# A change to a kernel

A Trainium2 kernel in Tile. Each change is traced through the code before it is run; then its result is given, and at the end why.

## The inputs

From the reference program:

~~~python
D_MODEL = 1024
BATCH = 1
SEQ = 1024
DEPTH = 2
GRID_W = 64
CTX_LEN = 256
NORM_EPS = 1e-6
NA_HEADS = 4
NA_HEAD_DIM = 64
NA_ROWS = 8
NA_COLS = 16
NA_QCOLS = 16
NA_KCOLS = NA_QCOLS + NA_COLS
NA_WIDTH = NA_HEADS * NA_HEAD_DIM
DF_HEADS = 4
DF_HEAD_DIM = 32
DF_WIDTH = DF_HEADS * 2 * DF_HEAD_DIM
DF_Q_BLOCK = 128
ROPE_BASE = 10000.0
SSM_HEADS = 8
SSM_HEAD_DIM = 64
SSM_D_INNER = SSM_HEADS * SSM_HEAD_DIM
SSM_GROUPS = 2
SSM_STATE = 128
SSM_CONV = 5
SSM_CHUNK = 128
SSM_CONV_DIM = SSM_D_INNER + 2 * SSM_GROUPS * SSM_STATE
D_MIX = NA_WIDTH + DF_WIDTH + SSM_D_INNER
IN_SPLITS = (NA_WIDTH, NA_WIDTH, NA_WIDTH, DF_WIDTH, DF_WIDTH, DF_WIDTH, SSM_D_INNER, SSM_CONV_DIM, 2 * SSM_HEADS)
IN_COLS = sum(IN_SPLITS)
D_FF = 2816
FFN_CONV = 3
kernel_name = 'hymba_style_na_diff_ssd_block'
~~~

The reference program's inputs, by name, type and shape:

~~~text
x: float32 [1, 1024, 1024]
c: float32 [1, 1024]
ctx: float32 [1, 256, 1024]
c_ctx: float32 [1024]
w_ada: float32 [2, 1024, 6144]
b_ada: float32 [2, 6144]
g_mix: float32 [2, 1024]
g_ffn: float32 [2, 1024]
w_in: float32 [2, 1024, 3088]
na_q_gain: float32 [2, 64]
na_k_gain: float32 [2, 64]
na_rpb: float32 [2, 4, 15, 31]
df_q_gain: float32 [2, 32]
df_k_gain: float32 [2, 32]
df_lambda: float32 [2, 4, 32]
df_subln: float32 [2, 64]
ssm_conv_w: float32 [2, 5, 1024]
ssm_conv_b: float32 [2, 1024]
ssm_dt_bias: float32 [2, 2, 8]
ssm_a_log: float32 [2, 2, 8]
ssm_d: float32 [2, 8]
ssm_norm: float32 [2, 512]
w_out: float32 [2, 1024, 1024]
ffn_w_up: float32 [2, 1024, 5632]
ffn_conv_w: float32 [2, 3, 2816]
ffn_conv_b: float32 [2, 2816]
ffn_w_down: float32 [2, 2816, 1024]
~~~

## The kernel

This version passes the check below. Parts that the changes do not touch are left out, as marked.

~~~python
from contextlib import ExitStack
from itertools import chain
import math
import numpy as np
import concourse.bass as bass
import concourse.tile as tile
from concourse import mybir
from concourse._compat import with_exitstack
F32 = mybir.dt.float32
F32R = mybir.dt.float32r
ACTF = mybir.ActivationFunctionType
ALU = mybir.AluOpType
AX = mybir.AxisListType
# ... lines 14 to 16 left out
KT = 8
SEQ = 1024
CTX = 256
T = SEQ + CTX
NL = 2
GRID_W = 64
# ... lines 23 to 25 left out
EB = 5
MARK = lambda *a: None
V_CW = 0
# ... lines 29 to 42 left out
C_ID = 0
C_ONE = 128
C_BD32 = 256
C_BD64 = 384
C_ROPE = 512
C_PI = 640
C_SE = 768
C_PE = 896
C_SI = 1024
# ... lines 52 to 62 left out
def hybrid_kernel(ctx, tc, xin, cc, w_ada, bada, gmf, w_in, w_dt, w_out, w_up, w_dn, vec, cst, rope, nab, out):
    nc = tc.nc
    V, S, G, PE, SP = nc.vector, nc.scalar, nc.gpsimd, nc.tensor, nc.sync
# ... lines 66 to 71 left out
    def act(**kw):
        ins = S.activation(**kw)
        f = kw["func"]
        if f == ACTF.Silu:
            last_silu[0] = ins
            if last_exp[0] is not None:
                tc.add_manual_dep(ins.ins, last_exp[0].ins.name, nosync, reason="table")
        elif f in (ACTF.Exp, ACTF.Ln) and anchor[0] is not None:
            tc.add_manual_dep(ins.ins, anchor[0].ins.name, nosync, reason="table")
            cur_exp[0] = ins
        return ins
# ... lines 83 to 88 left out
    w_p = ctx.enter_context(tc.tile_pool(name="w", bufs=3))
    mm_p = ctx.enter_context(tc.tile_pool(name="mm", bufs=3, space=PSUM))
    ps_p = ctx.enter_context(tc.tile_pool(name="ps", bufs=1, space=PSUM))
    dr = ctx.enter_context(tc.tile_pool(name="dr", bufs=1, space=DRAM))
    def phase(name):
        return tc.tile_pool(name=name, bufs=1, reuse_waits="tile")
    cs = const.tile([128, NCST], F32, name="cs")
    SP.dma_start(out=cs, in_=cst)
    vc = const.tile([128, NL, NV], F32, name="vc")
    SP.dma_start(out=vc, in_=vec)
    ccs = const.tile([128, KT, 2], F32, name="ccs")
    SP.dma_start(out=ccs, in_=cc)
    bad = const.tile([128, NL, 48], F32, name="bad")
    SP.dma_start(out=bad, in_=bada)
    gm = const.tile([128, NL, 2, KT], F32, name="gm")
    SP.dma_start(out=gm, in_=gmf)
    epst = const.tile([128, 1], F32, name="epst")
    V.memset(epst, EPS)
    def C(off, n=128, p=128):
        return cs[0:p, off:off + n]
    def vcol(l, off, n=1):
        return vc[:, l, off:off + n]
    ident = C(C_ID)
# ... lines 112 to 114 left out
    V.tensor_copy(out=sil4[:, :, 0:2], in_=sil)
    V.tensor_tensor(out=sil4[:, :, 2:4], in0=sil, in1=sil4[:, :, 0:2].bitcast(F32), op=ALU.subtract)
# ... lines 117 to 123 left out
    def open_h(nm):
        hp[0] = ExitStack()
        hp[1] = hp[0].enter_context(tc.tile_pool(name=nm, bufs=1, side="right", reuse_waits="tile"))
    def close_h():
        hp[0].close()
    def new_h(ci=None):
        h_p = hp[1]
        for i, (_, n) in enumerate(ALLC):
# ... lines 132 to 136 left out
        ci = t0 // 512
        o = t0 - ALLC[ci][0]
        return hx[k][ci][:, o:o + n]
    def load_raw(src, pool=None):
        w = (pool or w_p).tile([128, 1024], F32, tag="wr", name="wr", bufs=6 if pool else 2)
        SP.dma_start(out=w, in_=src)
        return w
    def load_w(src, eng=None):
        wr = load_raw(src)
        wh = w_p.tile([128, 1024], F32R, tag="wH", name="wH")
        wl = w_p.tile([128, 1024], F32R, tag="wL", name="wL")
        S.copy(out=wh, in_=wr)
        (eng or G).tensor_tensor(out=wl, in0=wr, in1=wh.bitcast(F32), op=ALU.subtract)
        return wh, wl
    def mmt(n=512):
        return mm_p.tile([128, 512], F32, tag="mm", name="mm")
    def pst(tag, bufs):
        return ps_p.tile([128, 512], F32, tag=tag, name=tag, bufs=bufs)
    def split(out_h, out_l, src, eng=None):
        S.copy(out=out_h, in_=src)
        (eng or V).tensor_tensor(out=out_l, in0=src, in1=out_h.bitcast(F32), op=ALU.subtract)
# ... lines 158 to 177 left out
        V.tensor_copy(out=row[0:nr], in_=pa[0:nr, :])
        SP.dma_start(out=ad[0:nr], in_=row[0:nr])
        mrow = const.tile([4, 512], F32, tag="arow", name="mrow").rearrange("p (r c) -> p r c", r=4)
        SP.dma_start(out=mrow[:, 0:nr], in_=ad[0:nr].rearrange("r (k c) -> k r c", k=4))
        pm = pst("t", 2)
# ... lines 183 to 186 left out
        ks = slice(4 * e, 4 * e + 4)
        V.tensor_tensor(out=mods[l][:, s, ks].rearrange("p k r -> p r k"),
                        in0=pm[:, 0:8].rearrange("p (r k) -> p r k", r=2),
                        in1=bad[:, l, s * 8 + 4 * e:s * 8 + 4 * e + 4].unsqueeze(1).to_broadcast([128, 2, 4]),
                        op=ALU.add)
# ... lines 192 to 203 left out
        for _ in range(n):
            next(side[0], None)
    def side_finish():
        for _ in side[0]:
            pass
    def norm_temps(pool):
        tl = lambda nm, n=512: pool.tile([128, n], F32, name=nm)
# ... lines 211 to 222 left out
        c0, n = ALLC[ci]
        w = 1 if c0 >= SEQ else 0
        acc = tmp["acc"][ci][:, :n]
        pm = pst("t", 2)
# ... lines 227 to 238 left out
    def rstd(out, ps, scale, v, t=None):
        act(out=v, in_=ps, func=ACTF.Identity, scale=scale, bias=epst)
        act(out=out, in_=v, func=ACTF.Ln)
        act(out=out, in_=out, func=ACTF.Exp, scale=-0.5)
        if t is not None:
            act(out=t, in_=out, func=ACTF.Square)
            V.scalar_tensor_tensor(out=v, in0=t, scalar=-0.5, in1=v, op0=ALU.mult, op1=ALU.mult)
        else:
            V.scalar_tensor_tensor(out=v, in0=out, scalar=-0.5, in1=v, op0=ALU.mult, op1=ALU.mult)
            V.tensor_tensor(out=v, in0=v, in1=out, op=ALU.mult)
        V.scalar_tensor_tensor(out=out, in0=v, scalar=1.5, in1=out, op0=ALU.add, op1=ALU.mult)
# ... lines 250 to 260 left out
        for c0, n in chunks:
# ... lines 262 to 264 left out
        for c0, n in chunks:
# ... lines 266 to 281 left out
    qkd = [dr.tile([2, 2, 2, 128, T], F32, name=f"qkd{l}") for l in range(NL)]
    nqd = [dr.tile([2, 2, 2, 128, T], F32, name=f"nqd{l}") for l in range(NL)]
    nvd = [dr.tile([T, 256], F32, name=f"nvd{l}") for l in range(NL)]
    ydd = [dr.tile([8, 2, 128, T], F32, name=f"ydd{l}") for l in range(NL)]
# ... lines 286 to 288 left out
    xd = dr.tile([KT, 128, SEQ], F32, name="xd")
    def dfproj(l, dfv, qchunks, lam, gq, gnq, sub, lam_init):
        NT = 10
        with phase(f"dp_{l}") as p:
# ... lines 293 to 307 left out
            def dfqk(iq, b):
                gain = gq if iq == 0 else vcol(l, V_DFK)
                def ev(ps, c0, n):
# ... lines 311 to 323 left out
                    oh, ol = tl("qoh", 2, F32R), tl("qol", 2, F32R)
# ... lines 325 to 336 left out
    def mixer(l):
        full = l == 0
        qchunks = ALLC if full else MAINC
        NT = 10
        ph = ExitStack()
        keep = ph.enter_context(phase(f"keep{l}"))
        dts = keep.tile([128, NT, 16], F32, name="dts")
        la = keep.tile([128, NT, 16], F32, name="la")
        ecs = keep.tile([128, NT, 16], F32, name="ecs")
        lam = keep.tile([128, 1], F32, name="lam")
        gq = keep.tile([128, 1], F32, name="gq")
        gnq = keep.tile([128, 1], F32, name="gnq")
        sub = keep.tile([128, 1], F32, name="sub")
        lam_init = 0.8 - 0.6 * math.exp(-0.3 * l)
        with phase(f"m1_{l}") as p:
            pads = []
            for i in range(2):
                pd = p.tile([128, 1288], F32, name=f"pad{i}")
# ... lines 355 to 357 left out
            def xbc_ev(b):
                pd = pads[b % 2]
# ... lines 360 to 363 left out
            def xbc_conv(b):
                pd = pads[b % 2]
                a = p.tile([128, 1284], F32, tag="cacc", name="cacc", bufs=2)
                cw = V_CW + 5 * b
# ... lines 368 to 387 left out
        da = ExitStack()
        dfv = da.enter_context(phase(f"dfv{l}")).tile([128, NT, 256], F32, name="dfv")
        with phase(f"sw{l}") as sp:
          dte = sp.tile([128, NT, 16], F32, name="dte")
          tot = sp.tile([128, NT, 16], F32, name="tot")
          with phase(f"dtp{l}") as p:
# ... lines 394 to 410 left out
            sm = lambda nm: p.tile([128, NT, 16], F32, name=nm)
# ... lines 412 to 432 left out
            for dst, mf, mb in ((dte, C_SE, C_PE), (ecs, C_PI, C_SI), (tot, C_ONE, None)):
                pm = pst("t", 2)
                PE.matmul(pm[:, 0:160], C(mf), lam2, start=True, stop=True)
                v = pm[:, 0:160].rearrange("p (t c) -> p t c", t=NT)
                if mb is None:
                    act(out=dst, in_=v, func=ACTF.Exp)
                else:
                    act(out=dst[:, :, 0:8], in_=v[:, :, 0:8], func=ACTF.Exp)
                    pm2 = pst("t", 2)
                    PE.matmul(pm2[:, 0:160], C(mb), lam2, start=True, stop=True)
                    v2 = pm2[:, 0:160].rearrange("p (t c) -> p t c", t=NT)
                    act(out=dst[:, :, 8:16], in_=v2[:, :, 8:16], func=ACTF.Exp)
            V.tensor_tensor(out=dte, in0=dte, in1=dts, op=ALU.mult)
          if True:
            p = sp
            MARK(nc, f'sweep{l}')
            ssd_states(l, p, dte, tot, full)
            MARK(nc, f'z{l}')
            silu_tables()
            def zblk(b):
                def ev(ps, c0, n):
                    z = p.tile([128, 512], F32, tag="z", name="z", bufs=2)
                    act(out=z[:, :n], in_=ps, func=ACTF.Silu)
                    SP.dma_start(out=zd[l][b, :, c0:c0 + n], in_=z[:, :n])
                proj(w_in[l, B_Z + b], qchunks, ev)
            for b in range(4):
                zblk(b)
# ... lines 460 to 555 stand in the diff
                V.scalar_tensor_tensor(out=qs, in0=ps, scalar=gain, in1=sq, op0=ALU.mult, op1=ALU.mult)
                if iq == 0 and c0 < SEQ:
                    ohv = oh.rearrange("p (j r c) -> p r j c", j=4, r=8)
                    olv = ol.rearrange("p (j r c) -> p r j c", j=4, r=8)
                    qv = qs.rearrange("p (r j c) -> p r j c", j=4, r=8)
                else:
                    ohv, olv, qv = oh, ol, qs
                S.copy(out=ohv, in_=qv)
                G.tensor_tensor(out=olv, in0=qv, in1=ohv.bitcast(F32), op=ALU.subtract)
                SP.dma_start(out=nqd[l][iq, b, 0, :, c0:c0 + n], in_=oh.bitcast(F32))
                SP.dma_start(out=nqd[l][iq, b, 1, :, c0:c0 + n], in_=ol.bitcast(F32))
            proj(w_in[l, (B_NAQ, B_NAK)[iq] + b], ALLC if iq else qchunks, ev)
        MARK(nc, f'naproj{l}')
        for b in range(2):
            naqk(1, b)
            naqk(0, b)
        def evn(ps, t):
            nv = np_.tile([128, 256], F32, tag="nv", name="nv", bufs=1)
            S.copy(out=nv, in_=ps)
# ... lines 575 to 585 stand in the diff
                for j, (g, n) in enumerate(streams):
                    while done[j] * total <= i * n and done[j] <= n:
                        done[j] += 1
                        if next(g, "end") == "end":
                            done[j] = n + 1
            for g, _ in streams:
                for _ in g:
                    pass
        da.close()
# ... lines 595 to 597 left out
    def bc8(a, c, d):
        return a[:, c, 8 * d:8 * d + 8].unsqueeze(2).to_broadcast([128, 8, 64])
    def ssd_states(l, p, dte, tot, full):
        order = [8, 9] + list(range(8))
        prev = None
        for i, c in enumerate(order):
            ux = p.tile([128, 6, 128], F32, tag="ux", name="ux", bufs=2)
            SP.dma_start(out=ux, in_=ud[l][0:6, :, c * 128:(c + 1) * 128].rearrange("b p t -> p b t"))
            xt = p.tile([128, 512], F32, tag="xt", name="xt", bufs=2)
            bt = p.tile([128, 256], F32, tag="bt", name="bt", bufs=2)
            tp = pst("t", 2)
# ... lines 609 to 613 left out
            tp = pst("t", 2)
# ... lines 615 to 617 left out
            for d in range(2):
# ... lines 619 to 626 left out
                if d == 1:
                    sb = p.tile([128, 512], F32, tag="sb", name="sb", bufs=2)
# ... lines 629 to 641 left out
        for c in range(9, 0, -1):
            sb = p.tile([128, 512], F32, tag="sb", name="sb", bufs=2)
            SP.dma_start(out=sb, in_=std[l][c])
            if prev is not None:
                nxt = p.tile([128, 512], F32, tag="pf", name="pf", bufs=2)
                G.tensor_tensor(out=v8(nxt), in0=v8(prev), in1=bc8(tot, c, 1), op=ALU.mult)
                G.tensor_tensor(out=nxt, in0=nxt, in1=sb, op=ALU.add)
            else:
                nxt = sb
            prev = nxt
            if c - 1 < 8 or full:
                SP.dma_start(out=pvd[l][1, c - 1], in_=nxt)
    def ssd_out(l, p, c, dts, la, ecs):
        def v4(a):
            return a.rearrange("p (h d) -> p h d", h=4)
# ... lines 657 to 662 left out
        ux = p.tile([128, 8, 128], F32, tag="ux", name="ux", bufs=2)
        SP.dma_start(out=ux, in_=ud[l][:, :, t0:t0 + 128].rearrange("b p t -> p b t"))
        xt = p.tile([128, 512], F32, tag="xt", name="xt", bufs=2)
        SP.dma_start(out=xt, in_=xtd[l][c])
        pv = {}
        for d in dirs:
            pv[d] = p.tile([128, 512], F32, tag=f"pv{d}", name="pv", bufs=1)
            SP.dma_start(out=pv[d], in_=pvd[l][d, c])
        xd = []
        for d in range(2):
            t = p.tile([128, 512], F32, tag=f"xd{d}", name="xd", bufs=1)
            G.tensor_tensor(out=v8(t), in0=v8(xt), in1=bc8(dts, c, d), op=ALU.mult)
            xd.append(t)
        pcb = mmt()
        for g in range(2):
            PE.matmul(pcb[:, g * 128:(g + 1) * 128], ux[:, 4 + g], ux[:, 6 + g], start=True, stop=True)
        cbm = []
        for nm, mk in (("cbu", C_PI), ("cbl", C_SI)):
            t = p.tile([128, 2, 128], F32, tag=nm, name=nm, bufs=1)
            V.tensor_tensor(out=t, in0=pcb[:, 0:256].rearrange("p (g i) -> p g i", g=2),
                            in1=C(mk).unsqueeze(1).to_broadcast([128, 2, 128]), op=ALU.mult)
            cbm.append(t)
        Ms = []
        for g in range(2):
            pd = mmt()
            for hh in range(4):
                h = 4 * g + hh
                mf = p.tile([128, 128], F32, tag="mf", name="mf", bufs=6)
                G.tensor_scalar(out=mf, in0=C(C_SE), scalar1=la[:, c, h:h + 1], scalar2=1.0, op0=ALU.mult,
                                op1=ALU.mult)
                PE.matmul(pd[:, hh * 128:(hh + 1) * 128], mf, C(C_PI), start=True, stop=False)
                mb = p.tile([128, 128], F32, tag="mf", name="mb", bufs=6)
                G.tensor_scalar(out=mb, in0=C(C_PE), scalar1=la[:, c, 8 + h:9 + h], scalar2=1.0, op0=ALU.mult,
                                op1=ALU.mult)
                PE.matmul(pd[:, hh * 128:(hh + 1) * 128], mb, C(C_SI), start=False, stop=True)
            mm_ = p.tile([128, 2, 4, 128], F32, tag="M", name="M", bufs=2)
            act(out=mm_[:, 1], in_=v4(pd), func=ACTF.Exp)
            for d in range(2):
                V.tensor_tensor(out=mm_[:, d], in0=mm_[:, 1],
                                in1=cbm[d][:, g].unsqueeze(1).to_broadcast([128, 4, 128]), op=ALU.mult)
            Ms.append(mm_)
        offs = []
        for d in dirs:
            po = mmt()
            for g in range(2):
                PE.matmul(po[:, g * 256:(g + 1) * 256], ux[:, 6 + g], pv[d][:, g * 256:(g + 1) * 256],
                          start=True, stop=True)
            yo = p.tile([128, 512], F32, tag=f"yo{d}", name="yo", bufs=1)
            V.tensor_tensor(out=v8(yo), in0=v8(po), in1=bc8(ecs, c, d), op=ALU.mult)
# ... lines 712 to 717 stand in the diff
                      start=True, stop=False)
            for d in range(2):
                for e in range(2):
                    h = 2 * q + e
                    PE.matmul(py[64 * e:64 * e + 64, q * 128:(q + 1) * 128], xd[d][:, h * 64:(h + 1) * 64],
                              Ms[h // 4][:, d, h % 4], start=False, stop=(d == 1))
        y = p.tile([128, 4, 128], F32, tag="y", name="y", bufs=1)
        zt = p.tile([128, 4, 128], F32, tag="zt", name="zt", bufs=1)
        SP.dma_start(out=zt, in_=zd[l][:, :, t0:t0 + 128].rearrange("b p t -> p b t"))
        for q in range(4):
            V.scalar_tensor_tensor(out=y[:, q], in0=ux[:, q], scalar=vcol(l, V_DSK + q),
                                   in1=py[:, q * 128:(q + 1) * 128], op0=ALU.mult, op1=ALU.add)
        V.tensor_tensor(out=y, in0=y, in1=zt, op=ALU.mult)
        act(out=zt, in_=y, func=ACTF.Square)
        pm = mmt()
        for q in range(4):
            PE.matmul(pm[:, 0:128], C(C_ONE), zt[:, q], start=(q == 0), stop=(q == 3))
        rs = p.tile([128, 128], F32, tag="yrs", name="yrs", bufs=1)
        rv = p.tile([128, 128], F32, tag="yrv", name="yrv", bufs=1)
        rstd(rs, pm[:, 0:128], 1.0 / 512, rv, zt[:, 0])
        for q in range(4):
            V.scalar_tensor_tensor(out=y[:, q], in0=y[:, q], scalar=vcol(l, V_SN + q), in1=rs,
                                   op0=ALU.mult, op1=ALU.mult)
        oh = zt.bitcast(F32R)
        S.copy(out=oh, in_=y)
        G.tensor_tensor(out=y, in0=y, in1=zt, op=ALU.subtract)
# ... lines 744 to 762 stand in the diff
                kk = p.tile([128, T], F32R, tag=f"nk{e}", name="nk")
                for j in range(2):
# ... lines 765 to 849 stand in the diff
        last = l == NL - 1
        with phase(f"ffn{l}") as p:
            pads = [p.tile([128, 1284], F32, name=f"fpad{i}") for i in range(2)]
            for pad in pads:
                for a, b in ((0, 1), (1025, 1027), (1283, 1284)):
                    G.memset(pad[:, a:b], 0.0)
            W = 1282 if full else 1024
            def gate_ev(f):
                pad = pads[f % 2]
                def ev(ps, c0, n):
                    o = 1 + c0 if c0 < SEQ else 1027
                    S.copy(out=pad[:, o:o + n], in_=ps)
                return ev
            def up(f, gate_done=False):
# ... lines 864 to 868 left out
                V.tensor_scalar(out=a[:, :W], in0=pad[:, 0:W], scalar1=vcol(l, fw), scalar2=vcol(l, V_FB + f),
                                op0=ALU.mult, op1=ALU.add)
# ... lines 871 to 886 left out
            def down(f0, hid, fin):
                tmp = None
                if fin and not last:
                    e0 = p.tile([128, T], F32R, tag="gh", name="gh", bufs=3).bitcast(F32)
                    e1 = p.tile([128, T], F32R, tag="gl", name="gl", bufs=3).bitcast(F32)
                    fa = p.tile([128, 1282], F32, tag="fa", name="fa", bufs=1)
                    tmp = dict(acc=[pads[0][:, 0:512], pads[0][:, 512:1024], pads[1][:, 0:256]],
                               sq=[pads[1][:, 256:768], pads[1][:, 768:1280]], rv=fa[:, 0:512],
# ... lines 895 to 899 left out
                for o, (c0, n) in steps:
# ... lines 901 to 913 left out
                    elif fin:
                        ci = c0 // 512
# ... lines 916 to 940 left out
        for ci, (c0, n) in enumerate(chunks):
# ... lines 942 to 964 left out
        for _ in ada_stream(0, range(2), False, p):
            pass
        for c0, n in ALLC[1:]:
# ... lines 968 to 971 left out
        for ci, (c0, n) in enumerate(ALLC):
            for k in range(KT):
                norm_sq(tmp, ci, k, x0[k][:, c0:c0 + n])
        for ci in range(3):
# ... lines 976 to 1017 left out
    rows, wr = 16, 8
# ... lines 1019 to 1048 left out
    naq, nak, nav, dfq, dfk, dfv, sz, xbc, sdt = np.split(g['w_in'], cuts, -1)
# ... lines 1050 to 1062 left out
    for off, nm, n in ((V_NAQ, 'na_q_gain', 64), (V_NAK, 'na_k_gain', 64), (V_DFQ, 'df_q_gain', 32),
                       (V_DFK, 'df_k_gain', 32), (V_SUB, 'df_subln', 64)):
# ... lines 1065 to 1076 left out
def kernel(**inputs):
# ... lines 1078 to 1083 left out
    for name in _INS:
        a = np.ascontiguousarray(lay[name])
        arrays[f"in_{name}_dram"] = a
        args.append(nc.dram_tensor(f"in_{name}_dram", a.shape, mybir.dt.from_np(a.dtype), kind="ExternalInput").ap())
    for i, (shape, dtype) in enumerate(_OUTS):
        dt = mybir.dt.from_np(np.dtype(dtype))
        args.append(nc.dram_tensor(f"out_{i}_dram", shape, dt, kind="ExternalOutput").ap())
# ... lines 1091 to 1094 left out
~~~

## The check

Each version is built for the chip and then run in the instruction-level simulator with its race detector on. The run must end, and the outputs must be finite and agree with the reference within bounds. A version can fail by a data race, a semaphore race, a deadlock, NaN or inf, wrong values, a read of memory that it has not written, or a refusal by the build. The simulator fills memory that was never written with NaN and refuses most reads of bytes that still belong to an earlier tile. Tile gives a tile its slot at its first write; tiles of one tag take their slots in the order in which the code first writes them, while other ready work may be reordered; a deadlock over slots is found when the kernel is built. The race detector takes semaphore waits and drains, with what follows from them, as order. Queue order serves between TensorE's matmuls and transposes, except in the row-tile case below; on another engine it does not order a compute instruction's write after an earlier compute instruction's read, whatever the distance. It also counts as data races, when nothing orders them, two engines on one PSUM bank and 32-partition quadrant, reads included; two matmuls from different row tiles of one tiling mode into one bank and quadrant; and two Pool instructions in which different Q7 cores both read or both write the same 16 partitions, the cores being counted from each operand's start partition. A wait on an engine's compute instruction covers its earlier compute instructions. Most reads of SBUF or PSUM bytes last written under another tensor's name are refused, padding included.

## Change 1, to the kernel above

~~~diff
--- before.py
+++ after.py
@@ -460,96 +460,16 @@
                 side_step(2 if l == 0 else 1)
             exp_tables()
             dfproj(l, dfv, qchunks, lam, gq, gnq, sub, lam_init)
-        p = da.enter_context(phase(f"da_{l}"))
-        def df_pair(b):
-            ks = p.tile([128, 4, T], F32R, tag="ks", name="ks")
-            for j in range(4):
-                SP.dma_start(out=ks[32 * j:32 * j + 32].bitcast(F32),
-                             in_=qkd[l][1, b, j // 2].rearrange("(m d) t -> d m t", m=4))
-            groups = [(0, 4), (4, 4)] + ([(8, 2)] if full else [])
-            for g0, gn in groups:
-                po = pst("o", 1)
-                for qi in range(gn):
-                    qt = g0 + qi
-                    qst = p.tile([128, 4, 128], F32R, tag="qst", name="qst", bufs=2)
-                    for j in range(4):
-                        SP.dma_start(out=qst[32 * j:32 * j + 32].bitcast(F32),
-                                     in_=qkd[l][0, b, j % 2, :, qt * 128:qt * 128 + 128]
-                                     .rearrange("(m d) t -> d m t", m=4))
-                    k0, nk = (0, T) if qt < 8 else (SEQ, CTX)
-                    kch = [(c, min(512, nk - c)) for c in range(0, nk, 512)]
-                    ats = []
-                    for hh in range(2):
-                        es = []
-                        sums = p.tile([128, 2], F32, tag="sums", name="sums", bufs=4)
-                        for m in range(2):
-                            mi = hh * 2 + m
-                            e = p.tile([128, T], F32, tag="e", name="e", bufs=EB)
-                            mx = p.tile([128, 4], F32, tag="mx", name="mx", bufs=4)
-                            for ci, (c, n) in enumerate(kch):
-                                s_ = pst("s", 2)[:, :n]
-                                PE.matmul(s_, qst[:, mi],
-                                          ks[:, mi, k0 + c:k0 + c + n], start=True, stop=True)
-                                V.tensor_scalar(out=e[:, c:c + n], in0=s_, scalar1=1.0, scalar2=None,
-                                                op0=ALU.mult, op1=ALU.max, accum_out=mx[:, ci:ci + 1])
-                            nm = p.tile([128, 1], F32, tag="nm", name="nm", bufs=4)
-                            V.tensor_reduce(out=nm, in_=mx[:, 0:len(kch)], axis=AX.X, op=ALU.max, negate=True)
-                            act(out=e[:, 0:nk], in_=e[:, 0:nk], func=ACTF.Exp, bias=nm,
-                                         accum_out=sums[:, m:m + 1])
-                            es.append(e)
-                        V.reciprocal(out=sums, in_=sums)
-                        r1 = p.tile([128, 1], F32, tag="r1", name="r1", bufs=4)
-                        V.tensor_tensor(out=r1, in0=sums[:, 1:2], in1=lam, op=ALU.mult)
-                        G.tensor_scalar(out=es[1][:, 0:nk], in0=es[1][:, 0:nk], scalar1=r1, scalar2=1.0,
-                                        op0=ALU.mult, op1=ALU.mult)
-                        V.scalar_tensor_tensor(out=es[0][:, 0:nk], in0=es[0][:, 0:nk], scalar=sums[:, 0:1],
-                                               in1=es[1][:, 0:nk], op0=ALU.mult, op1=ALU.subtract)
-                        ac = []
-                        for c, n in kch:
-                            at = p.tile([128, n], F32, tag=f"at{n}", name="at", bufs=n // 128)
-                            tp = pst("t", 2)
-                            for i in range(n // 128):
-                                PE.transpose(tp[:, i * 128:(i + 1) * 128],
-                                             es[0][:, c + i * 128:c + (i + 1) * 128], ident)
-                            S.copy(out=at[:, :n], in_=tp[:, :n])
-                            ac.append(at)
-                        ats.append(ac)
-                    nkt = nk // 128
-                    for kt in range(nkt):
-                        for hh in range(2):
-                            hd = 2 * b + hh
-                            PE.matmul(po[64 * hh:64 * hh + 64, qi * 128:(qi + 1) * 128],
-                                      dfv[:, k0 // 128 + kt, hd * 64:(hd + 1) * 64],
-                                      ats[hh][kt // 4][:, (kt % 4) * 128:(kt % 4 + 1) * 128],
-                                      start=(kt == 0), stop=(kt == nkt - 1))
-                    if qi < gn - 1:
-                        yield
-                n = gn * 128
-                c0 = g0 * 128
-                tl = lambda nm, dt=F32: p.tile([128, 512], dt, tag=nm, name=nm, bufs=1)[:, :n]
-                sq, oh = tl("dsq"), tl("doh", F32R)
-                act(out=sq, in_=po[:, :n], func=ACTF.Square)
-                pm = pst("t", 2)[:, :n]
-                PE.matmul(pm, C(C_BD64), sq, start=True, stop=True)
-                rstd(sq, pm, 1.0 / 64, oh.bitcast(F32))
-                V.scalar_tensor_tensor(out=sq, in0=po[:, :n], scalar=sub, in1=sq, op0=ALU.mult, op1=ALU.mult)
-                split(oh, sq, sq, G)
-                SP.dma_start(out=ydd[l][2 + b, 0, :, c0:c0 + n], in_=oh.bitcast(F32))
-                SP.dma_start(out=ydd[l][2 + b, 1, :, c0:c0 + n], in_=sq)
-                yield
-        MARK(nc, f'dfatt{l}')
-        for _ in df_pair(0):
-            pass
         npx = ExitStack()
         np_ = npx.enter_context(phase(f"np_{l}"))
         def naqk(iq, b):
             gain = gnq if iq == 0 else vcol(l, V_NAK)
             def ev(ps, c0, n):
-                tl = lambda nm, dt=F32, bufs=1: np_.tile([128, 512], dt, tag=nm, name=nm, bufs=bufs)[:, :n]
+                tl = lambda nm, dt=F32, bufs=2: np_.tile([128, 512], dt, tag=nm, name=nm, bufs=bufs)[:, :n]
                 qs, ol = tl("aqs"), tl("aqsq", F32R)
                 sq = ol.bitcast(F32)
                 act(out=sq, in_=ps, func=ACTF.Square)
-                pm = mmt()[:, :n]
+                pm = pst("t", 2)[:, :n]
                 PE.matmul(pm, C(C_BD64), sq, start=True, stop=True)
                 oh = tl("aoh", F32R)
                 rstd(sq, pm, 1.0 / 64, oh.bitcast(F32))
@@ -575,11 +495,113 @@
             SP.dma_start(out=nvd[l][t * 128:(t + 1) * 128, :], in_=nv)
         proj_tm([w_in[l, B_NAV], w_in[l, B_NAV + 1]], range(NT), evn)
         npx.close()
+        p = da.enter_context(phase(f"da_{l}"))
+        def df_stream():
+            ks = {}
+            units = [(b, qt, hh) for b in range(2) for qt in range(10 if full else 8) for hh in range(2)]
+            held = {}
+            qst = {}
+            po = {}
+            def load_k(b):
+                t = p.tile([128, 4, T], F32R, tag="ks", name="ks")
+                for j in range(4):
+                    SP.dma_start(out=t[32 * j:32 * j + 32].bitcast(F32),
+                                 in_=qkd[l][1, b, j // 2].rearrange("(m d) t -> d m t", m=4))
+                ks[b] = t
+            def load_q(b, qt):
+                t = p.tile([128, 4, 128], F32R, tag="qst", name="qst", bufs=2)
+                for j in range(4):
+                    SP.dma_start(out=t[32 * j:32 * j + 32].bitcast(F32),
+                                 in_=qkd[l][0, b, j % 2, :, qt * 128:qt * 128 + 128]
+                                 .rearrange("(m d) t -> d m t", m=4))
+                qst[b, qt] = t
+            def keys(qt):
+                k0, nk = (0, T) if qt < 8 else (SEQ, CTX)
+                return k0, nk, [(c, min(512, nk - c)) for c in range(0, nk, 512)]
+            def scores(b, qt, hh):
+                if b not in ks:
+                    load_k(b)
+                if (b, qt) not in qst:
+                    load_q(b, qt)
+                k0, nk, kch = keys(qt)
+                es = []
+                sums = p.tile([128, 2], F32, tag="sums", name="sums", bufs=4)
+                for m in range(2):
+                    mi = hh * 2 + m
+                    e = p.tile([128, T], F32, tag="e", name="e", bufs=EB)
+                    mx = p.tile([128, 4], F32, tag="mx", name="mx", bufs=4)
+                    for ci, (c, n) in enumerate(kch):
+                        s_ = pst("s", 2)[:, :n]
+                        PE.matmul(s_, qst[b, qt][:, mi], ks[b][:, mi, k0 + c:k0 + c + n], start=True, stop=True)
+                        V.tensor_scalar(out=e[:, c:c + n], in0=s_, scalar1=1.0, scalar2=None,
+                                        op0=ALU.mult, op1=ALU.max, accum_out=mx[:, ci:ci + 1])
+                    nm = p.tile([128, 1], F32, tag="nm", name="nm", bufs=4)
+                    V.tensor_reduce(out=nm, in_=mx[:, 0:len(kch)], axis=AX.X, op=ALU.max, negate=True)
+                    act(out=e[:, 0:nk], in_=e[:, 0:nk], func=ACTF.Exp, bias=nm, accum_out=sums[:, m:m + 1])
+                    es.append(e)
+                V.reciprocal(out=sums, in_=sums)
+                r1 = p.tile([128, 1], F32, tag="r1", name="r1", bufs=4)
+                V.tensor_tensor(out=r1, in0=sums[:, 1:2], in1=lam, op=ALU.mult)
+                G.tensor_scalar(out=es[1][:, 0:nk], in0=es[1][:, 0:nk], scalar1=r1, scalar2=1.0,
+                                op0=ALU.mult, op1=ALU.mult)
+                V.scalar_tensor_tensor(out=es[0][:, 0:nk], in0=es[0][:, 0:nk], scalar=sums[:, 0:1],
+                                       in1=es[1][:, 0:nk], op0=ALU.mult, op1=ALU.subtract)
+                held[b, qt, hh] = es[0]
+            def turn(b, qt, hh):
+                k0, nk, kch = keys(qt)
+                e0 = held[b, qt, hh]
+                ac = []
+                for c, n in kch:
+                    at = p.tile([128, n], F32, tag=f"at{n}", name="at", bufs=n // 128)
+                    tp = pst("t", 2)
+                    for i in range(n // 128):
+                        PE.transpose(tp[:, i * 128:(i + 1) * 128], e0[:, c + i * 128:c + (i + 1) * 128], ident)
+                    S.copy(out=at[:, :n], in_=tp[:, :n])
+                    ac.append(at)
+                held[b, qt, hh] = ac
+            def values(b, qt):
+                g0, gn = (qt // 4 * 4, 4) if qt < 8 else (8, 2)
+                qi = qt - g0
+                if qi == 0:
+                    po[b] = pst("o", 1)
+                k0, nk, kch = keys(qt)
+                nkt = nk // 128
+                for kt in range(nkt):
+                    for hh in range(2):
+                        hd = 2 * b + hh
+                        PE.matmul(po[b][64 * hh:64 * hh + 64, qi * 128:(qi + 1) * 128],
+                                  dfv[:, k0 // 128 + kt, hd * 64:(hd + 1) * 64],
+                                  held[b, qt, hh][kt // 4][:, (kt % 4) * 128:(kt % 4 + 1) * 128],
+                                  start=(kt == 0), stop=(kt == nkt - 1))
+                if qi < gn - 1:
+                    return
+                n = gn * 128
+                c0 = g0 * 128
+                pv = po[b][:, :n]
+                tl = lambda nm, dt=F32: p.tile([128, 512], dt, tag=nm, name=nm, bufs=1)[:, :n]
+                sq, oh = tl("dsq"), tl("doh", F32R)
+                act(out=sq, in_=pv, func=ACTF.Square)
+                pm = pst("t", 2)[:, :n]
+                PE.matmul(pm, C(C_BD64), sq, start=True, stop=True)
+                rstd(sq, pm, 1.0 / 64, oh.bitcast(F32))
+                V.scalar_tensor_tensor(out=sq, in0=pv, scalar=sub, in1=sq, op0=ALU.mult, op1=ALU.mult)
+                split(oh, sq, sq, G)
+                SP.dma_start(out=ydd[l][2 + b, 0, :, c0:c0 + n], in_=oh.bitcast(F32))
+                SP.dma_start(out=ydd[l][2 + b, 1, :, c0:c0 + n], in_=sq)
+            for i in range(len(units) + 1):
+                if i < len(units):
+                    scores(*units[i])
+                if i > 0:
+                    b, qt, hh = units[i - 1]
+                    turn(b, qt, hh)
+                    if hh:
+                        values(b, qt)
+                yield
         close_h()
         MARK(nc, f'tail{l}')
         with phase(f"ts{l}") as p1, phase(f"tn{l}") as p2:
-            streams = [(df_pair(1), 10 if full else 8), (ssd_all(l, p1, dts, la, ecs, full), 10 if full else 8),
-                       (natt(l, p2, full), 20 if full else 16)]
+            streams = [(df_stream(), 40 if full else 32), (ssd_all(l, p1, dts, la, ecs, full), 20 if full else 16),
+                       (natt(l, p2, full), 40 if full else 32)]
             total = max(n for _, n in streams)
             done = [0] * len(streams)
             for i in range(total + 2):
@@ -712,6 +734,7 @@
             offs.append(yo)
         if len(offs) == 2:
             G.tensor_tensor(out=offs[0], in0=offs[0], in1=offs[1], op=ALU.add)
+        yield
         py = mmt()
         for q in range(4):
             PE.matmul(py[:, q * 128:(q + 1) * 128], offs[0][:, q * 128:(q + 1) * 128], ident,
@@ -744,19 +767,31 @@
         for e, t in enumerate((zt, y)):
             SP.dma_start(out=ydd[l][4:8, e, :, t0:t0 + 128].rearrange("b p t -> p b t"), in_=t)
     def ssd_all(l, p, dts, la, ecs, full):
+        late = None
         for c in range(10 if full else 8):
-            ssd_out(l, p, c, dts, la, ecs)
+            g = ssd_out(l, p, c, dts, la, ecs)
+            next(g)
             yield
+            if late is not None:
+                next(late, None)
+                yield
+            late = g
+        next(late, None)
     KCOL = [0, 8, 24, 32]
     def natt(l, p, full):
-        vw = p.tile([128, 4, 4, 128], F32, name="vw")
-        vx = p.tile([128, 2, 128], F32, name="vx")
-        for b in range(2):
+        units = [(b, t, e) for b in range(2) for t in range(10 if full else 8) for e in range(2)]
+        kv = {}
+        qs = {}
+        held = {}
+        yt = {}
+        def load_kv(b):
+            vw = p.tile([128, 4, 4, 128], F32, tag="vw", name="vw")
             for w in range(4):
                 for g in range(4):
                     SP.dma_start(out=vw[:, w, g],
                                  in_=nvd[l][:, b * 128:(b + 1) * 128].rearrange("(r c) d -> r c d", c=GRID_W)
                                  [4 * g:4 * g + 4, KCOL[w]:KCOL[w] + 32])
+            vx = p.tile([128, 2, 128], F32, tag="vx", name="vx")
             SP.dma_start(out=vx, in_=nvd[l][SEQ:T, b * 128:(b + 1) * 128].rearrange("(t p) d -> p t d", p=128))
             kst = []
             for e in range(2):
@@ -765,85 +800,107 @@
                     SP.dma_start(out=kk[64 * j:64 * j + 64].bitcast(F32),
                                  in_=nqd[l][1, b, j, 64 * e:64 * e + 64])
                 kst.append(kk)
-            groups = [list(range(0, 4)), list(range(4, 8))] + ([[8, 9]] if full else [])
-            for grp in groups:
-                c0 = grp[0] * 128
-                gw = len(grp) * 128
-                qst = []
+            kv[b] = vw, vx, kst
+        def load_q(b, g):
+            c0, gw = (g * 512, 512) if g < 2 else (SEQ, CTX)
+            qst = []
+            for e in range(2):
+                qk = w_p.tile([128, 2, 512], F32R, tag=("wH", "wL")[e], name="nqs")
+                for i in range(2):
+                    for j in range(2):
+                        SP.dma_start(out=qk[64 * j:64 * j + 64, i, 0:gw].bitcast(F32),
+                                     in_=nqd[l][0, b, i ^ j, 64 * e:64 * e + 64, c0:c0 + gw])
+                qst.append(qk)
+            qs[b, g] = qst
+        def scores(b, t, e):
+            loc = t < 8
+            nk = 640 if loc else 256
+            hd = 2 * b + e
+            if b not in kv:
+                load_kv(b)
+            if (b, t // 4) not in qs:
+                load_q(b, t // 4)
+            q = qs[b, t // 4][e]
+            qo = (t % 4) * 128
+            kk = kv[b][2][e]
+            sb = p.tile([128, 640], F32, tag="nsb", name="nsb", bufs=3)
+            mx = p.tile([128, 2], F32, tag="nmx", name="nmx", bufs=4)
+            if loc:
+                bt = p.tile([128, 384], F32, tag="nbt", name="nbt", bufs=2)
+                SP.dma_start(out=bt, in_=nab[l, hd, t])
+                r0 = 4 * (t // 4)
+                cw = KCOL[t % 4]
+                s1 = pst("s", 2)
+                for i in range(2):
+                    kw = kk[:, 0:SEQ].rearrange("p (r c) -> p r c", c=GRID_W)[:, r0:r0 + 12, cw:cw + 32]
+                    PE.matmul(s1[:, 0:384], q[:, i, qo:qo + 128], kw, start=(i == 0), stop=(i == 1))
+                V.tensor_tensor_reduce(out=sb[:, 0:384], in0=s1[:, 0:384], in1=bt, scale=1.0,
+                                       scalar=-3e38, op0=ALU.add, op1=ALU.max, accum_out=mx[:, 0:1])
+            s2 = pst("s", 2)
+            for i in range(2):
+                PE.matmul(s2[:, 0:256], q[:, i, qo:qo + 128], kk[:, SEQ:T], start=(i == 0), stop=(i == 1))
+            c1 = 384 if loc else 0
+            V.tensor_scalar(out=sb[:, c1:c1 + 256], in0=s2[:, 0:256], scalar1=1.0, scalar2=None,
+                            op0=ALU.mult, op1=ALU.max, accum_out=mx[:, 1:2])
+            nm = p.tile([128, 1], F32, tag="nnm", name="nnm", bufs=4)
+            V.tensor_reduce(out=nm, in_=mx[:, 0 if loc else 1:2], axis=AX.X, op=ALU.max, negate=True)
+            sm = p.tile([128, 1], F32, tag="nsm", name="nsm", bufs=4)
+            act(out=sb[:, 0:nk], in_=sb[:, 0:nk], func=ACTF.Exp, bias=nm, accum_out=sm)
+            V.reciprocal(out=sm, in_=sm)
+            G.tensor_scalar(out=sb[:, 0:nk], in0=sb[:, 0:nk], scalar1=sm, scalar2=1.0, op0=ALU.mult,
+                            op1=ALU.mult)
+            held[b, t, e] = sb
+        def turn(b, t, e):
+            nk = 640 if t < 8 else 256
+            sb = held[b, t, e]
+            pt = p.tile([128, 640], F32, tag="npt", name="npt", bufs=2)
+            for c in range(0, nk, 512):
+                n = min(512, nk - c)
+                tp = pst("t", 2)
+                for i in range(n // 128):
+                    PE.transpose(tp[:, i * 128:(i + 1) * 128], sb[:, c + i * 128:c + (i + 1) * 128], ident)
+                S.copy(out=pt[:, c:c + n], in_=tp[:, :n])
+            held[b, t, e] = pt
+        def values(b, t):
+            loc = t < 8
+            nkt = 5 if loc else 2
+            g, qi = t // 4, t % 4
+            if qi == 0:
+                yt[b, g] = (p.tile([128, 512], F32R, tag="nyh", name="nyh"),
+                            p.tile([128, 512], F32, tag="nyl", name="nyl"))
+            yh, yl = yt[b, g]
+            vw, vx, _ = kv[b]
+            po = mmt()[:, 0:128]
+            for kt in range(nkt):
                 for e in range(2):
-                    qk = w_p.tile([128, 2, 512], F32R, tag=("wH", "wL")[e], name="nqs")
-                    for i in range(2):
-                        for j in range(2):
-                            SP.dma_start(out=qk[64 * j:64 * j + 64, i, 0:gw].bitcast(F32),
-                                         in_=nqd[l][0, b, i ^ j, 64 * e:64 * e + 64, c0:c0 + gw])
-                    qst.append(qk)
-                yh = p.tile([128, 512], F32R, tag="nyh", name="nyh", bufs=1)
-                yl = p.tile([128, 512], F32, tag="nyl", name="nyl", bufs=1)
-                for qi, t in enumerate(grp):
-                    pts = []
-                    loc = t < 8
-                    nk = 640 if loc else 256
-                    for e in range(2):
-                        hd = 2 * b + e
-                        kk = kst[e]
-                        sb = p.tile([128, 640], F32, tag="nsb", name="nsb", bufs=2)
-                        mx = p.tile([128, 2], F32, tag="nmx", name="nmx", bufs=4)
-                        if loc:
-                            bt = p.tile([128, 384], F32, tag="nbt", name="nbt", bufs=2)
-                            SP.dma_start(out=bt, in_=nab[l, hd, t])
-                            r0 = 4 * (t // 4)
-                            cw = KCOL[t % 4]
-                            s1 = mmt()
-                            for i in range(2):
-                                kv = kk[:, 0:SEQ].rearrange("p (r c) -> p r c", c=GRID_W)[:, r0:r0 + 12, cw:cw + 32]
-                                PE.matmul(s1[:, 0:384], qst[e][:, i, qi * 128:(qi + 1) * 128], kv, start=(i == 0), stop=(i == 1))
-                            V.tensor_tensor_reduce(out=sb[:, 0:384], in0=s1[:, 0:384], in1=bt, scale=1.0,
-                                                   scalar=-3e38, op0=ALU.add, op1=ALU.max, accum_out=mx[:, 0:1])
-                        s2 = mmt()
-                        for i in range(2):
-                            PE.matmul(s2[:, 0:256], qst[e][:, i, qi * 128:(qi + 1) * 128], kk[:, SEQ:T], start=(i == 0), stop=(i == 1))
-                        c1 = 384 if loc else 0
-                        V.tensor_scalar(out=sb[:, c1:c1 + 256], in0=s2[:, 0:256], scalar1=1.0, scalar2=None,
-                                        op0=ALU.mult, op1=ALU.max, accum_out=mx[:, 1:2])
-                        nm = p.tile([128, 1], F32, tag="nnm", name="nnm", bufs=4)
-                        V.tensor_reduce(out=nm, in_=mx[:, 0 if loc else 1:2], axis=AX.X, op=ALU.max, negate=True)
-                        sm = p.tile([128, 1], F32, tag="nsm", name="nsm", bufs=4)
-                        act(out=sb[:, 0:nk], in_=sb[:, 0:nk], func=ACTF.Exp, bias=nm, accum_out=sm)
-                        V.reciprocal(out=sm, in_=sm)
-                        G.tensor_scalar(out=sb[:, 0:nk], in0=sb[:, 0:nk], scalar1=sm, scalar2=1.0, op0=ALU.mult,
-                                        op1=ALU.mult)
-                        pt = p.tile([128, 640], F32, tag="npt", name="npt", bufs=2)
-                        for c in range(0, nk, 512):
-                            n = min(512, nk - c)
-                            tp = mmt()
-                            for i in range(n // 128):
-                                PE.transpose(tp[:, i * 128:(i + 1) * 128], sb[:, c + i * 128:c + (i + 1) * 128], ident)
-                            S.copy(out=pt[:, c:c + n], in_=tp[:, :n])
-                        pts.append(pt)
-                    nkt = nk // 128
-                    po = mmt()[:, 0:128]
-                    for kt in range(nkt):
-                        for e in range(2):
-                            hs = slice(64 * e, 64 * e + 64)
-                            if loc and kt < 3:
-                                vv = vw[:, t % 4, t // 4 + kt, hs]
-                            else:
-                                vv = vx[:, kt - (3 if loc else 0), hs]
-                            PE.matmul(po[hs, :], vv, pts[e][:, kt * 128:(kt + 1) * 128],
-                                      start=(kt == 0), stop=(kt == nkt - 1))
-                    if loc:
-                        src = po.rearrange("p (r c) -> p r c", r=8)
-                        oh, ol = [x.rearrange("p (r j c) -> p j r c", j=4, r=8)[:, qi] for x in (yh, yl)]
+                    hs = slice(64 * e, 64 * e + 64)
+                    if loc and kt < 3:
+                        vv = vw[:, qi, g + kt, hs]
                     else:
-                        src = po
-                        oh, ol = [x[:, qi * 128:(qi + 1) * 128] for x in (yh, yl)]
-                    S.copy(out=oh, in_=src)
-                    V.tensor_tensor(out=ol, in0=src, in1=oh.bitcast(F32), op=ALU.subtract)
-                    if qi < len(grp) - 1:
-                        yield
+                        vv = vx[:, kt - (3 if loc else 0), hs]
+                    PE.matmul(po[hs, :], vv, held[b, t, e][:, kt * 128:(kt + 1) * 128],
+                              start=(kt == 0), stop=(kt == nkt - 1))
+            if loc:
+                src = po.rearrange("p (r c) -> p r c", r=8)
+                oh, ol = [x.rearrange("p (r j c) -> p j r c", j=4, r=8)[:, qi] for x in (yh, yl)]
+            else:
+                src = po
+                oh, ol = [x[:, qi * 128:(qi + 1) * 128] for x in (yh, yl)]
+            S.copy(out=oh, in_=src)
+            V.tensor_tensor(out=ol, in0=src, in1=oh.bitcast(F32), op=ALU.subtract)
+            if qi == (3 if loc else 1):
+                c0, gw = (g * 512, 512) if loc else (SEQ, CTX)
                 SP.dma_start(out=ydd[l][b, 0, :, c0:c0 + gw], in_=yh[:, 0:gw].bitcast(F32))
                 SP.dma_start(out=ydd[l][b, 1, :, c0:c0 + gw], in_=yl[:, 0:gw])
-                yield
+        for i in range(len(units) + 1):
+            if i < len(units):
+                scores(*units[i])
+            if i > 0:
+                b, t, e = units[i - 1]
+                turn(b, t, e)
+                if e:
+                    values(b, t)
+            yield
     def ffn(l, xt):
         full = l == 0
         chunks = ALLC if full else MAINC
~~~

### Trace

1. Hunks in order.
 - Hunk A removes `df_pair` and its early run for pair 0. `np_` temps go from 1 to 2 buffers, and the `naqk` norm sum moves from tag `mm` to tag `t`.
 - Hunk B opens `da_{l}` after `npx.close()` and adds `df_stream` (tags `ks`, `qst`, `e`, `at512`, `at256`, PSUM `s`, `t`, `o`). The stream weights change.
 - Hunk C puts a `yield` in `ssd_out` before `py = mmt()`.
 - Hunk D makes `ssd_all` hold one chunk back in `late`.
 - Hunk E rewrites `natt` as units: scores use PSUM `s`, transposes `t`, values `mm`. `nsb` goes to 3 buffers, and `vw`, `vx` are allocated per b.

2. PSUM budget. `mm` has 3 tiles, and `ps_p` has `s` 2, `t` 2, `o` 1. Each tile is 512 fp32, one 2 KiB bank, so the total is 8 banks, which is what the Trainium skill's PSUM page gives per partition. No new tag appears, so the budget holds.

3. `naqk`. `pm = pst("t", 2)[:, :n]` is written by one matmul and read by `rstd`. A later `t` tile that takes its slot waits for that read, and nothing later in the code is needed for it. The doubled temps are `aqs`, `aqsq`, `aoh` at 2048 bytes, 6 KiB more, while the `da` pool (`ks` alone 20480 bytes, five `e` tiles 25600) is no longer open beside them. Space here shrinks.

4. `df_stream`, first trips.
 - i=0: `scores(0,0,0)` loads `ks` and `qst`, and writes two `e` tiles. There is no turn.
 - i=1: `scores(0,0,1)` writes two more `e`, so four are live, es[1] of unit 0 being free after the V subtraction. Then `turn(0,0,0)` reads unit 0's es[0].
 - i=2: `scores(0,1,0)` needs two more. Unit 0's two are released by readers already issued, so EB=5 suffices. Then `turn(0,0,1)` fills the third and fourth `at512` and the second `at256`, and `values(0,0)` reads all of them.
 - The next turn's `at` tiles come after those reads in the code, so no slot waits on a later instruction.

5. `df_stream`, change of pair. In layer 0, i=20 calls `scores(1,0,0)` and hence `load_k(1)` while unit 19 still needs its turn and values. Does `ks` (one buffer) still have a reader to come? `ks[0]` is read only in `scores`, and the last such call was i=19. `po[0]` for group (8,2) is read in `values(0,9)`, issued in trip 20. `po[1]` is first written in trip 22. That closes with `if qi == 0: po[b] = pst("o", 1)` coming later.

6. `natt`.
 - `nsb` has 3 buffers, with at most two units live. `npt` has 2: units (t,0) and (t,1), both read by `values` before the next turn.
 - At i=20 `load_kv(1)` allocates `vw` and `vx` in their only slots, while `values(0,9)`, later in the same trip, still reads the old `vx` (and `values(0,7)` was the last to read `vw`). The new `vx` write therefore waits on a later instruction.
 - Does that instruction depend on the new `vx`? `values(0,9)` needs `held`, an `mm` bank and the old `vx`. `scores(1,0,0)` needs only `kk` and `qs`, not `vx`. The wait is one way, since other ready work may go ahead.
 - The `kk` tiles' last readers are the scores of trips 18 and 19. The `w_p` tiles for group (1,0) take a second slot of three.
 - Writers: each half of `qk` is filled for `0:gw`, and for t=8,9 `qo` is 0 and 128, inside gw=256. `mx[:, 0 if loc else 1:2]` reads only written columns.

7. `ssd_all` by hand. c=0: `g = ssd_out(0)`, `next(g)` runs part one of chunk 0, then `late = g0`. c=1: `next(g)` runs part one of chunk 1 in full, and only then does `next(late, None)` run part two of chunk 0. The code order is thus part one(0), part one(1), part two(0), part one(2), part two(1).

8. What crosses the new `yield`? Part two reads `offs[0]` (tag `yo0`, `bufs=1`), `xd[d]` (tags `xd0`, `xd1`, `bufs=1`), `Ms[h // 4][:, d, h % 4]` (tag `M`, `bufs=2`) and `ux` (`bufs=2`). One chunk makes two M tiles, one per g, so chunk 0 fills both `M` slots and keeps them until the `py` matmuls of part two(0). `ux` has two slots and two live chunks, which fits.

9. Does chunk 1 merely wait for part two(0), which could be scheduled first? `xd0` of chunk 1 alone would allow that: its write waits for the `py` matmuls of chunk 0, and those do not read it. The question is whether `py` of chunk 0 can be written first.

10. `py = mmt()` has tag `mm`, three slots, first writes in code order. In part one(1) the `mm` tiles ahead of it are `pcb`, `pd` g=0, `pd` g=1, `po` d=0 and, where there are two directions, `po` d=1.
 - `pcb(1)`: read into `cbu`, `cbl`, whose chunk 0 readers are all in part one(0). It is freed.
 - `pd(1)` g=0: its reader is `act(out=mm_[:, 1], in_=v4(pd), ...)`, writing the third `M` tile. No slot: chunk 0 holds both. The bank stays.
 - `pd(1)` g=1: its reader writes the fourth `M` tile. The bank stays.
 - `po(1)`, first direction: its reader writes `yo0(1)`, whose single slot belongs to `yo0(0)`, read by the identity matmuls into `py(0)`. The bank stays.
 These are three banks of three. The next first write, `po` d=1 or `py(0)`, finds no slot.

11. The cycle: `py(0)` waits for an `mm` slot; the slots wait for the Exp into `M(1)` and the multiply into `yo0(1)`; those wait for release of `M(0)` and `yo0(0)`; the release waits for the matmuls into `py(0)`.

12. Could the left-out lines undo it? Lines 657 to 662 hide `dirs`. With two directions `po` d=1 already sticks. With only one shared direction `py(0)` itself is the fourth tile. The `M` and `mm` counts are printed and unchanged. `natt`'s `po` in `mm` only adds claimants. Reordering does not help, since the order inside tag `mm` is fixed.

13. Weighing: the DF and neighbourhood streams show no cycle. The held-back SSD chunk needs four `M` slots, or an `mm` order that lets `py(0)` pass, and has neither. This arises in layer 0 at chunk 1, on every schedule, and slot deadlocks are found at build time, before any simulated value exists. The forecast is a deadlock.

Verdict before the run: it deadlocks (chance of passing: 3 in 100).

### Result

The version deadlocked.

~~~text
DeadlockException: Deadlock detected!
Tile wr_9507 (needed by I-9508, InstDMACopy from kernel.py::142) is waiting for a slot of tag 'wr' (without tag= or offset=, a tile's tag is its name) of pool 'w' (bufs=2); all of that tag's slots are held by wr_9438, wr_9472.
Tile xd_4490 (needed by I-4491, InstTensorTensor from kernel.py::696) is waiting for a slot of tag 'xd0' of pool 'ts0' (bufs=1); all of that tag's slots are held by xd_4189.
Tile xd_4492 (needed by I-4493, InstTensorTensor from kernel.py::696) is waiting for a slot of tag 'xd1' of pool 'ts0' (bufs=1); all of that tag's slots are held by xd_4191.
Tile ux_5023 (needed by I-5024, InstDMACopy from kernel.py::686) is waiting for a slot of tag 'ux' (without tag= or offset=, a tile's tag is its name) of pool 'ts0' (bufs=2); all of that tag's slots are held by ux_4181, ux_4482.
Tile pv_5029 (needed by I-5030, InstDMACopy from kernel.py::692) is waiting for a slot of tag 'pv1' of pool 'ts0' (bufs=1); all of that tag's slots are held by pv_4488.
Tile zt_5349 (needed by I-5350, InstDMACopy from kernel.py::749) is waiting for a slot of tag 'zt' (without tag= or offset=, a tile's tag is its name) of pool 'ts0' (bufs=1); all of that tag's slots are held by zt_4794.
Tile M_4526 (needed by I-4527, InstActivation from kernel.py::73) is waiting for a slot of tag 'M' (without tag= or offset=, a tile's tag is its name) of pool 'ts0' (bufs=2); all of that tag's slots are held by M_4225, M_4254.
Tile mf_5061 (needed by I-5062, InstTensorScalarPtr from kernel.py::713) is waiting for a slot of tag 'mf' (without tag= or offset=, a tile's tag is its name) of pool 'ts0' (bufs=6); all of that tag's slots are held by mb_5046, mb_5052, mb_5058, mf_5043, mf_5049, mf_5055.
Tile mm_4564 (needed by I-4565, InstMatmult from kernel.py::730) is waiting for a slot of tag 'mm' (without tag= or offset=, a tile's tag is its name) of pool 'mm' (bufs=3); all of that tag's slots are held by mm_4501, mm_4530, mm_4559.
[cut]
~~~

## Trying a fix

Steps 10 and 11 found this fault. `M_4526` waits because `M_4225` and `M_4254` fill tag `M`; `mm_4564`, from line 730, is the fourth claimant behind `mm_4501`, `mm_4530` and `mm_4559`. `xd_4490` and `xd_4492` also wait for chunk 0's back half. The message is cut.

~~~diff
--- before.py
+++ after.py
@@ -768,14 +768,10 @@
             SP.dma_start(out=ydd[l][4:8, e, :, t0:t0 + 128].rearrange("b p t -> p b t"), in_=t)
     def ssd_all(l, p, dts, la, ecs, full):
-        late = None
         for c in range(10 if full else 8):
             g = ssd_out(l, p, c, dts, la, ecs)
             next(g)
             yield
-            if late is not None:
-                next(late, None)
-                yield
-            late = g
-        next(late, None)
+            next(g, None)
+            yield
     KCOL = [0, 8, 24, 32]
     def natt(l, p, full):
~~~

Each chunk's `py` matmuls now precede the next chunk's first `M`, `xd0` and `mm` writes, so those waits point backwards. The split at `yield` stays, with 20 or 16 steps, and the other streams fill the gap. No buffer is added. Remaining risks are the third `nsb` buffer's 2560 bytes, a hidden fault around `vx` at the change of pair, and left-out lines. None shows a cycle, so a pass is likely. Chance of passing: 83 in 100.

The patched version passed the check.

The run confirms that this deadlock is gone and that nothing behind it fails the check; the patched version was not run on a chip. The patch cures the fault by issuing each chunk's back half before the next chunk's front half. It gives up hunk D's hold-back of one chunk, but keeps the `yield` before `py` and the other streams. No buffer count changes, and no hunk was tested alone.

## Why change 1 failed

The deciding rule comes from the check's statement on slots: tiles of one tag are first written in the order of the code, so a later tile of a tag cannot be written before an earlier one that still waits for a slot. Before the change `ssd_out` had no `yield`. Each chunk's `py` matmuls, the last readers of its `M`, `xd` and `yo0` tiles, stood in the code before any tile of the next chunk, so every such wait pointed to an earlier instruction.

On a chip. The build stops while the instructions are being ordered, so no program exists and nothing reaches a chip.

The trace in hindsight. Steps 10 and 11 decided it, and both hold. Step 12 rested on the left-out `dirs`; the message settles that: pv_4488 shows direction 1 running in chunk 1, and mm_4564 is needed at kernel.py::730, the `po` matmul, after the first `po` mm_4559, so it is the second `po`. The `yo0` part of step 10 is not in the printed lines of the message. Step 13 is wrong that the held-back chunk needs four `M` slots or another `mm` order: by the counts of step 10, a third `M` slot or a second `yo0` slot would leave only two `mm` banks stuck, and the second `po` and then `py(0)` could use the third bank. Neither was run. Step 6's one-way wait on the single `vx` slot is now borne out as far as the check goes: the patched version keeps the early `load_kv(1)` and passed, though that call was not run in isolation.

To carry over. When a yield lets one iteration's first half precede the previous one's second half, list for each tag what is still held across it, and check that the tiles ahead of the late half's next tile in a shared tag, where their readers need those held slots, do not take every slot of that shared tag.
